# A change to a kernel

A Trainium2 kernel in raw Bass. Each change is traced through the code before it is run; then its result is given, and at the end why.

## The inputs

From the reference program:

~~~python
D_MODEL = 1024
BATCH = 1
SEQ = 256
DEPTH = 2
GRID_W = 64
CTX_LEN = 256
MLA_HEADS = 8
QK_NOPE = 64
QK_ROPE = 32
V_DIM = 64
Q_LORA = 256
KV_LORA = 128
Q_BLOCK = 128
ROPE_BASE = 10000.0
ATTN_SCALE = (QK_NOPE + QK_ROPE) ** -0.5
ATTN_W = MLA_HEADS * V_DIM
POOL_WINDOWS = (2, 4, 8, 16)
POOL_GROUPS = 4
POOL_W = D_MODEL // 2
POOL_GC = POOL_W // POOL_GROUPS
IN_W = Q_LORA + KV_LORA + QK_ROPE + POOL_W
IN_SPLITS = (Q_LORA, Q_LORA + KV_LORA, Q_LORA + KV_LORA + QK_ROPE)
MIX_W = ATTN_W + POOL_W
FNET_GROUPS = 4
FNET_GC = D_MODEL // FNET_GROUPS
D_FF_DENSE = 2816
N_EXPERTS = 8
TOP_K = 2
D_FF_EXPERT = 3584
N_EVEN = (DEPTH + 1) // 2
N_ODD = DEPTH // 2
EPS = 1e-6
kernel_name = "hybrid_mla_pool_fnet_moe_prefix_dit"
_drawn_inputs = setup_inputs
def setup_inputs(seed: int = 0) -> dict:
    key = jax.random.key(seed)
    ks = iter(jax.random.split(key, 32))
    D = D_MODEL
    HQ = MLA_HEADS * (QK_NOPE + QK_ROPE)
    HKV = MLA_HEADS * (QK_NOPE + V_DIM)
    def nrm(shape, scale):
        return jax.random.normal(next(ks), shape, jnp.float32) * scale
    return {
        "x": nrm((BATCH, SEQ, D), 1.0),
        "c": nrm((BATCH, D), 1.0),
        "ctx": nrm((BATCH, CTX_LEN, D), 1.0),
        "c_ctx": nrm((D,), 1.0),
        "ada_w": nrm((DEPTH, D, 6 * D), 0.5 * D ** -0.5),
        "ada_b": nrm((DEPTH, 6 * D), 0.02),
        "norm_mix_g": 1.0 + nrm((DEPTH, D), 0.02),
        "norm_ffn_g": 1.0 + nrm((DEPTH, D), 0.02),
        "mix_in_w": nrm((N_EVEN, D, IN_W), D ** -0.5),
        "cq_norm_g": 1.0 + nrm((N_EVEN, Q_LORA), 0.02),
        "ckv_norm_g": 1.0 + nrm((N_EVEN, KV_LORA), 0.02),
        "w_uq": nrm((N_EVEN, Q_LORA, HQ), Q_LORA ** -0.5),
        "w_ukv": nrm((N_EVEN, KV_LORA, HKV), KV_LORA ** -0.5),
        "pool_w": nrm((N_EVEN, POOL_GROUPS, POOL_GC, POOL_GC), POOL_GC ** -0.5),
        "pool_scale": 1.0 + nrm((N_EVEN, POOL_W), 0.02),
        "mix_out_w": nrm((N_EVEN, MIX_W, D), MIX_W ** -0.5),
        "ffn_w1": nrm((N_EVEN, D, D_FF_DENSE), D ** -0.5),
        "ffn_w3": nrm((N_EVEN, D, D_FF_DENSE), D ** -0.5),
        "ffn_w2": nrm((N_EVEN, D_FF_DENSE, D), D_FF_DENSE ** -0.5),
        "fnet_out_w": nrm((N_ODD, D, D), D ** -0.5),
        "router_w": nrm((N_ODD, D, N_EXPERTS), D ** -0.5),
        "moe_w1": nrm((N_ODD, N_EXPERTS, D, D_FF_EXPERT), D ** -0.5),
        "moe_w3": nrm((N_ODD, N_EXPERTS, D, D_FF_EXPERT), D ** -0.5),
        "moe_w2": nrm((N_ODD, N_EXPERTS, D_FF_EXPERT, D), D_FF_EXPERT ** -0.5),
        "final_g": 1.0 + nrm((D,), 0.02),
    }
def setup_inputs(seed=0):
    import zlib
    import numpy as np
    out = dict(_drawn_inputs(seed))
    spreads = {}
    factors = {'ctx': 4.238,
     'norm_mix_g': 6.921,
     'norm_ffn_g': 4.216,
     'cq_norm_g': 8.0,
     'ckv_norm_g': 8.0,
     'pool_scale': 6.458,
     'final_g': 2.851}
    for name, (base, spread) in spreads.items():
        noise = np.random.default_rng([zlib.crc32(name.encode()), seed]).standard_normal(out[name].shape)
        drawn = base * np.exp(spread * noise) if base else spread * noise
        out[name] = __import__('jax').numpy.asarray(drawn.astype(out[name].dtype))
    for name, factor in factors.items():
        out[name] = (out[name] * factor).astype(out[name].dtype)
    return out
~~~

## The kernel

This version passes the check below. Parts that the changes do not touch are left out, as marked.

~~~python
import math
from contextlib import ExitStack
import numpy as np
import concourse.bass as bass
from concourse import mybir
F32 = mybir.dt.float32
F32R = mybir.dt.float32r
I32 = mybir.dt.int32
ALU = mybir.AluOpType
ACT = mybir.ActivationFunctionType
AX_X = mybir.AxisListType.X
P = 128
D = 1024
KD = D // P
T = 256
TC = 256
TA = T + TC
GRID_W = 64
HEADS, NOPE, ROPE, VD = 8, 64, 32, 64
QK = NOPE + ROPE
Q_LORA, KV_LORA = 256, 128
WINDOWS = (2, 4, 8, 16)
NG = 4
# ... lines 24 to 31 left out
CAP = 96
# ... lines 33 to 35 left out
UNIT_SLOTS = 3
PIECE = 2048
PIECE_SLOTS = 14
RING = PIECE_SLOTS * PIECE
SCRATCH = UNIT_SLOTS * UNIT
# ... lines 41 to 44 left out
MIXER_BUFFERS = 3
PRODUCTS = ((0, 0), (0, 1), (1, 0))
# ... lines 47 to 116 left out
def build(nc, vec_d, con_d, rope_d, x_d, ctx_d, ada_d, mixa_d, mixb_d, attn_d, mixout_d, ffn_d,
          dft_d, fnet_d, router_d, moe_d, out_d):
    ctx = ExitStack()
    with ctx:
        def sb(name, cols, dt=F32):
            return ctx.enter_context(nc.sbuf_tensor(name, [P, cols], dt))
        def sem(name):
            return ctx.enter_context(nc.semaphore(name))
        ring = sb("ring", RING)
        split = sb("split", 6 * PIECE + 2 * KD * CAP + 2 * 4 * CAP, F32R)
# ... lines 127 to 129 left out
        ada = sb("ada", 2 * 96)
        moda = sb("moda", 5 * KD)
# ... lines 132 to 136 left out
        bank = [ctx.enter_context(nc.psum_tensor(f"bank{b}", [P, 512], F32)) for b in range(8)]
        def view(t, at, *dims):
            n = int(np.prod(dims))
            v = t[:, at:at + n]
            if len(dims) == 2:
                return v.rearrange("p (a b) -> p a b", a=dims[0])
            if len(dims) == 3:
                return v.rearrange("p (a b c) -> p a b c", a=dims[0], b=dims[1])
            return v
        def C(name):
            return con[:, CON[name][0]:CON[name][1]]
        def V(name):
            return vec[:, VEC[name][0]:VEC[name][1]]
        x = view(xT, 0, KD, T)
        cond = view(condp, 0, KD, 32)
        scratch = SCRATCH
        square = view(ring, scratch, KD, TA)
        keys = view(ring, scratch, HEADS, TA)
        h_all = view(ring, scratch + 4096, KD, TA)
        values = view(ring, scratch + 4096, 4, HEADS * VD)
        probs = view(ring, scratch + 6144, 4, TA)
        ctxT = view(ring, scratch + 8192, KD, TC)
        queries = view(ring, scratch + 8192, HEADS, T)
# ... lines 160 to 166 stand in the diff
        krT = view(ring, scratch + 15360, TA)
        ada_rows = view(ring, scratch + 15872, 512)
        square_l = view(ring, scratch, KD, T)
        h = view(ring, scratch + 4096, KD, T)
        gate_tmp = view(ring, scratch + 6144, 2, 2, T)
        hidden_tmp = view(ring, scratch + 7168, 2, T)
# ... lines 173 to 188 left out
        rank_at = view(work, 4736, 2, TABLE)
        gate_at = view(work, 4800, 2, TABLE)
        assert TABLE == 32 and 3072 + 2 * NG * PADDED == 5248
        high_d = view(split, 0, SPLITS_DENSE, PIECE)
# ... lines 193 to 198 stand in the diff
        high_e = [view(split, 2 * n * PIECE, PIECE) for n in range(SPLITS)]
        low_e = [view(split, (2 * n + 1) * PIECE, PIECE) for n in range(SPLITS)]
        x_parts = view(split, 6 * PIECE, 2, KD, CAP)
        hidden_e_parts = view(split, 6 * PIECE + 2 * KD * CAP, 2, 4, CAP)
        def plain(ap):
            return ap.bitcast(F32)
# ... lines 205 to 207 left out
        unit_free = [sem(f"unit_free{i}") for i in range(UNIT_SLOTS)]
        piece_in = [sem(f"piece_in{i}") for i in range(PIECE_SLOTS)]
        scratch_free = sem("scratch_free")
        cond_ready = sem("cond_ready")
        rows_ready, rows_taken, ada_ready, ada_taken = (
            sem("rows_ready"), sem("rows_taken"), sem("ada_ready"), sem("ada_taken"))
        rows_zero = sem("rows_zero")
# ... lines 215 to 221 stand in the diff
        lora_squared, lora_mean, lora_root, lora_ready = (
            sem("lora_squared"), sem("lora_mean"), sem("lora_root"), sem("lora_ready"))
        prep_ready, prep_act, prep_dve = sem("prep_ready"), sem("prep_act"), sem("prep_dve")
        kr_roped, kr_spread, pooled = sem("kr_roped"), sem("kr_spread"), sem("pooled")
        scores_ready, max_ready, exp_ready, probs_ready = (
            sem("scores_ready"), sem("max_ready"), sem("exp_ready"), sem("probs_ready"))
        probsT_ready, probsT_taken = sem("probsT_ready"), sem("probsT_taken")
        pv_ready, pv_taken = sem("pv_ready"), sem("pv_taken")
        pool_ready, pool_taken = sem("pool_ready"), sem("pool_taken")
        proj_ready, residual = sem("proj_ready"), sem("residual")
# ... lines 232 to 234 left out
        mixer_high, mixer_low, mixer_used = sem("mixer_high"), sem("mixer_low"), sem("mixer_used")
# ... lines 236 to 253 left out
        units, first_unit = [], {}
        def add(name, src, cols):
# ... lines 256 to 260 left out
        for part in range(1):
# ... lines 262 to 264 left out
        for part in (1, 2, 3):
# ... lines 266 to 282 left out
        def unit_slot(n):
            return n % UNIT_SLOTS
        def unit_wait(eng, n):
            eng.wait_ge(unit_in[unit_slot(n)], 16 * (n // UNIT_SLOTS + 1))
        def rows_of(run):
            return rstd[:, T:TA] if run == 6 else ada_rows[:, 0:P * len(RUNS[run][1])]
        def piece_view(n):
            u = first_unit[f"ffn{n // 2}"]
            return view(ring, unit_slot(u) * UNIT + (n % 2) * PIECE, PIECE)
        last_slots = [unit_slot(len(units) - n) for n in (3, 2, 1)]
        SLOT_ORDER = [7, 10, 11, 12, 9, 13] + [2 * u + n for u in last_slots for n in range(2)] + [6, 8]
# ... lines 294 to 301 stand in the diff
            mixer_pieces += [(u, k, cols, MIXER_AT[name] + 2048 * (n % MIXER_BUFFERS))
                             for n, (u, k, cols) in enumerate(pieces)]
        def mixer_source(m):
            u, k, cols, _ = mixer_pieces[m]
            return view(ring, unit_slot(u) * UNIT + k * cols, 2 * cols)
        def mixer_part(m, n):
            _, _, cols, at = mixer_pieces[m]
            return view(split, at + 1024 * n, 2 * cols)
# ... lines 310 to 313 left out
        MIX_BANKS, FFN_BANKS, FNET_BANKS = (0, 1, 4, 5), (4, 5, 6, 7), (2, 3, 4, 5)
        RUNS = [(part, (0, 1, 2, 3), 6, 7) for part in range(4)] + [(4, (0, 1, 2, 3), 2, 3), (5, (0, 1), 0, 1), (5, (2, 3), 7, 7)]
# ... lines 316 to 323 left out
        ITEMS = [(hd, q) for hd in range(HEADS) for q in range(2)]
# ... lines 325 to 330 left out
        def _(sp):
            def unit_load(n):
                src, cols = units[n]
                s = unit_slot(n)
                if n >= UNIT_SLOTS:
                    sp.wait_ge(unit_free[s], n // UNIT_SLOTS)
                sp.dma_start(ring[:, s * UNIT:s * UNIT + cols], src).then_inc(unit_in[s], 16)
            def slot_free(q):
# ... lines 339 to 345 left out
                elif slot < 2 * UNIT_SLOTS:
                    sp.wait_ge(unit_free[slot // 2], unit_uses[slot // 2])
# ... lines 348 to 384 left out
            sp.dma_start(out_d, view(ring, 0, KD * T)).then_inc(stored, 16)
            sp.wait_ge(stored, 16)
        @block.gpsimd
        def _(pool):
            n_step = [0]
            def link(ins):
                n_step[0] += 1
                ins.then_inc(pool_step, 1)
                pool.wait_ge(pool_step, n_step[0])
# ... lines 394 to 406 left out
            for g, w in enumerate(WINDOWS):
# ... lines 408 to 412 left out
                nc.gpsimd.tensor_tensor(at, at, pool0[:, g, PAD:PAD + T], ALU.subtract).then_inc(pooled, 1)
        @block.scalar
        def _(act):
            act.wait_ge(vec_in, 16)
            act.wait_ge(rows_zero, 2)
            nc.scalar.activation(cond[:, :, 0:2], V("cond").rearrange("p (a b) -> p a b", a=KD), ACT.Silu).then_inc(cond_ready, 1)
            act.wait_ge(x_in, 16)
            nc.scalar.activation(square[:, :, 0:T], x, ACT.Square).then_inc(squared, 1)
# ... lines 421 to 426 stand in the diff
            def shifts(done, target, halves):
                for k in range(KD):
                    for n, (lo, shift) in enumerate(halves):
                        act.wait_ge(scaled, done + k * len(halves) + n + 1)
                        nc.scalar.activation(target[:, k, lo:lo + T], target[:, k, lo:lo + T], ACT.Identity,
                                             bias=shift(k)).then_inc(h_ready, 1)
            def adac(layer, part, k, who=0):
# ... lines 434 to 450 stand in the diff
            nc.scalar.activation(rstd[:, 0:T], bank[0][:, 0:T], ACT.Sqrt, bias=C("eps"),
                                 scale=float(D) / Q_LORA).then_inc(lora_root, 1)
            nc.scalar.activation(lora_sq[:, 1, :], bank[1][:, :], ACT.Sqrt, bias=C("eps"),
                                 scale=float(D) / KV_LORA).then_inc(lora_root, 1)
            for n, (kind, p) in enumerate(PREP):
# ... lines 456 to 459 left out
                if kind == "q":
                    nc.scalar.activation(queries[0:QK, 2 * p:2 * p + 2, :],
                                         b[0:QK, :].rearrange("p (a b) -> p a b", a=2), ACT.Copy).then_inc(prep_act, 1)
                elif kind == "k":
                    nc.scalar.activation(keys[0:NOPE, 2 * p, :], b[0:NOPE, :], ACT.Copy)
                    nc.scalar.activation(keys[0:NOPE, 2 * p + 1, :], b[NOPE:P, :], ACT.Copy).then_inc(prep_act, 1)
                else:
                    nc.scalar.activation(values[:, p, :], b[:, :], ACT.Copy).then_inc(prep_act, 1)
                if (kind, p) == ("q", 3):
                    act.wait_ge(kr_roped, 1)
                    for hd in range(HEADS):
                        nc.scalar.activation(keys[NOPE:QK, hd, :], krT[NOPE:QK, :], ACT.Copy).then_inc(kr_spread, 1)
            act.wait_ge(pooled, NG)
            def turn_probs(n):
                hd, q = ITEMS[n]
                act.wait_ge(probsT_ready, n + 1)
                if hd >= 2:
                    act.wait_ge(pv_ready, hd - 1)
                nc.scalar.activation(probsT[:, hd % 2, :, q * P:(q + 1) * P],
                                     bank[3 + n % 2][:, :].rearrange("p (a b) -> p a b", a=4), ACT.Copy).then_inc(probsT_taken, 1)
            for n in range(len(ITEMS)):
# ... lines 481 to 483 left out
                if n >= 4:
                    act.wait_ge(probsT_ready, n - 3)
                nc.scalar.activation(probs[:, n % 4, :], bank[n % 3][:, :], ACT.Exp, bias=small[:, 32 + n:33 + n],
# ... lines 487 to 502 stand in the diff
                    nc.scalar.activation(square_l[:, k, :], x[:, k, :], ACT.Square).then_inc(squared, 1)
            squares(0)
            root(1, bank[6][:, 0:T])
            act.wait_ge(ada_taken, 2)
            for k in range(KD):
                act.wait_ge(scaled, 16 + k + 1)
                nc.scalar.activation(h_parts[:, 0, k, :], h[:, k, :], ACT.Identity, bias=adac(0, 3, k)).then_inc(h_high, 1)
            for q in range(len(DENSE)):
                if q % 2 == 0:
                    unit_wait(act, first_unit[f"ffn{q // 2}"])
                if q >= SPLITS_DENSE:
                    act.wait_ge(used, q - SPLITS_DENSE + 1)
                nc.scalar.activation(high_d[:, q % SPLITS_DENSE, :], piece_view(q), ACT.Copy).then_inc(high_ready, 1)
# ... lines 516 to 522 left out
                if done >= 0 and DENSE[done][0] == "w3":
# ... lines 524 to 527 left out
                    nc.scalar.activation(hidden_parts[g % 2][:, 0], hidden_tmp, ACT.Copy).then_inc(hidden_high, 1)
# ... lines 529 to 532 left out
            unit_wait(act, first_unit["dft"])
            nc.scalar.activation(rows_parts[0], dft_rows, ACT.Copy).then_inc(rows_high, 1)
            for f in range(8):
                act.wait_ge(spec_ready, f + 1)
                nc.scalar.activation(spectrum[0][:, f // NG, f % NG, :], bank[2 + f % 4][:, :], ACT.Copy).then_inc(spec_high, 1)
            for f in range(4):
                act.wait_ge(four_ready, f + 1)
                nc.scalar.activation(fourier[0][:, 2 * f:2 * f + 2, :],
                                     bank[(6, 7, 0, 1)[f]][:, :].rearrange("p (a b) -> p a b", a=2), ACT.Copy).then_inc(four_high, 1)
            mixer_highs("fnet")
            def make_high(i, q):
                act.wait_ge(piece_in[q % PIECE_SLOTS], 16 * (PIECES // PIECE_SLOTS) * i + 16 * (q // PIECE_SLOTS + 1))
                nc.scalar.activation(high_e[q % SPLITS], landed(q), ACT.Copy).then_inc(e_high, 1)
# ... lines 546 to 559 left out
            def take_gathered(i):
                act.wait_ge(gathered, i + 1)
                for n in range(2):
                    ins = nc.scalar.activation(x_parts[:, 0, 4 * n:4 * n + 4, :],
                                               bank[5 + n][:, 0:4 * CAP].rearrange("p (a b) -> p a b", a=4), ACT.Copy)
                ins.then_inc(x_high, 1)
            def take_y(done):
                act.wait_ge(e_used, PIECES * done)
                nc.scalar.activation(y_tok[:, 0:512], bank[2][0:CAP, :], ACT.Copy).then_inc(y_act, 1)
            def hidden_top(i, b):
# ... lines 570 to 572 left out
                nc.scalar.activation(hidden_e_parts[:, 0], bank[4][:, 0:4 * CAP].rearrange("p (a b) -> p a b", a=4),
                                     ACT.Copy).then_inc(e_hidden_high, 1)
            def expert(i):
                first = isinstance(i, int)
                for q in range(PIECES):
# ... lines 578 to 592 left out
                    if q == 28:
                        act.wait_ge(spread_turned, i + 1)
                        nc.scalar.activation(spread, bank[7][0:CAP, 0:T], ACT.Copy).then_inc(spread_taken, 1)
# ... lines 596 to 606 left out
        @block.vector
        def _(dve):
            n_step = [0]
            def link(ins):
# ... lines 611 to 616 stand in the diff
                    ada[:, at - 1:at - 1 + 2 * KD].rearrange("p (a b) -> p a b", b=2)[:, :, 1]
                link(nc.vector.scalar_tensor_tensor(out=moda[:, slot * KD:(slot + 1) * KD], in0=scale, scalar=1.0,
                                                    in1=V(name)[:, lo:lo + KD], op0=ALU.add, op1=ALU.mult))
            def take_rows(run):
# ... lines 621 to 625 left out
            def take_ada(run):
                dve.wait_ge(ada_ready, run + 1)
                part, us, _, b = RUNS[run]
                at, n = 96 * (part // PARTS) + 32 * (part % PARTS) + 8 * us[0], 8 * len(us)
                turned = bank[b][:, 0:16 * n].rearrange("p (a b) -> p a b", b=32)
                for who in range(2):
                    out = ada[:, at:at + n].rearrange("p (a b) -> p a b", b=2)[:, :, who]
                    ins = nc.vector.tensor_tensor(out, turned[:, :, who], V("ada_b")[:, at // 2:(at + n) // 2], ALU.add)
                ins.then_inc(ada_taken, 1)
                dve.wait_ge(ada_taken, run + 1)
            def reciprocal(stage, n):
                dve.wait_ge(root_ready, stage + 1)
                link(nc.vector.reciprocal(rstd[:, 0:n], rstd[:, 0:n]))
            def scale(source, target, slot, lo=0):
                for k in range(KD):
# ... lines 641 to 663 stand in the diff
                                                   op0=ALU.mult, op1=ALU.add).then_inc(residual, 1)
            dve.wait_ge(vec_in, 16)
            reciprocal(0, TA)
            for k in range(KD):
                for n, source in enumerate((x, ctxT)):
                    nc.vector.tensor_tensor(h_all[:, k, n * T:(n + 1) * T], source[:, k, :],
                                            rstd[:, n * T:(n + 1) * T], ALU.mult).then_inc(scaled, 1)
            take_rows(0)
            take_ada(0)
            modulation(0, "mix_g", 0, 0, 1)
            modulation(1, "mix_g", 0, 0, 1, who=1)
# ... lines 675 to 683 stand in the diff
            nc.vector.tensor_copy(krT[0:QK, :], bank[5][0:QK, :]).then_inc(kv_taken, 1)
            dve.wait_ge(cq_taken, 1)
            dve.wait_ge(kv_taken, 2)
            dve.wait_ge(lora_root, 2)
            link(nc.vector.reciprocal(rstd[:, 0:T], rstd[:, 0:T]))
            for k in range(2):
                nc.vector.scalar_tensor_tensor(out=cqT[:, k, :], in0=cqT[:, k, :], scalar=V("cq_g")[:, k:k + 1],
                                               in1=rstd[:, 0:T], op0=ALU.mult, op1=ALU.mult).then_inc(lora_ready, 1)
            link(nc.vector.reciprocal(lora_sq[:, 1, :], lora_sq[:, 1, :]))
            nc.vector.scalar_tensor_tensor(out=ckvT, in0=ckvT, scalar=V("ckv_g"), in1=lora_sq[:, 1, :],
                                           op0=ALU.mult, op1=ALU.mult).then_inc(lora_ready, 1)
# ... lines 695 to 706 left out
            for n, (kind, p) in enumerate(PREP):
# ... lines 708 to 711 left out
                if kind == "kr":
                    ins = roped(lambda c: krT[NOPE:QK, 0:T], b, rope_tmp, 1)
                    ins.then_inc(kr_roped, 1)
                    dve.wait_ge(kr_roped, 1)
                    nc.vector.memset(small[:, 30:31], 0.0).then_inc(prep_dve, 1)
                else:
                    roped(lambda c: queries[NOPE:QK, 2 * p + c, :], b, rope_tmp, 2).then_inc(prep_dve, 1)
                    dve.wait_ge(prep_dve, PREP_BY[:n + 1].count("dve"))
            take_rows(1)
            def attended(hd):
                dve.wait_ge(pv_ready, hd + 1)
# ... lines 723 to 729 stand in the diff
                nc.vector.tensor_scalar(probs[:, n % 4, :], probs[:, n % 4, :], small[:, 48 + n:49 + n], None,
                                        ALU.mult).then_inc(probs_ready, 1)
            for n in range(len(ITEMS)):
                if n >= 5 and n % 2:
# ... lines 734 to 736 left out
                nc.vector.tensor_scalar(small[:, 32 + n:33 + n], small[:, 32 + n:33 + n], -SCALE, None,
                                        ALU.mult).then_inc(max_ready, 1)
# ... lines 739 to 742 left out
            normalised(len(ITEMS) - 1)
            for hd in range(6, HEADS):
                attended(hd)
# ... lines 746 to 752 stand in the diff
                                               in1=rstd[:, 0:T], op0=ALU.mult, op1=ALU.mult).then_inc(scaled, 1)
            dve.wait_ge(scaled, 16 + KD)
            for k in range(KD):
                dve.wait_ge(h_high, k + 1)
                at = 2 * (KD * 3 + k)
                nc.vector.scalar_tensor_tensor(out=h_parts[:, 1, k, :], in0=h[:, k, :], scalar=ada[:, at:at + 1],
                                               in1=plain(h_parts[:, 0, k, :]), op0=ALU.add, op1=ALU.subtract).then_inc(h_low, 1)
            for q in range(len(DENSE)):
                coming = q - SPLITS_DENSE
                if coming >= 0 and DENSE[coming][0] == "w3":
# ... lines 763 to 768 left out
                    nc.vector.tensor_tensor(hidden_tmp, gate_tmp[:, g % 2],
                                            bank[1][:, :].rearrange("p (a b) -> p a b", a=2),
                                            ALU.mult).then_inc(hidden_ready, 1)
                dve.wait_ge(high_ready, q + 1)
                nc.vector.tensor_tensor(low_d[:, q % SPLITS_DENSE, :], piece_view(q), plain(high_d[:, q % SPLITS_DENSE, :]),
                                        ALU.subtract).then_inc(low_ready, 1)
                if q % 2 or q == len(DENSE) - 1:
                    u = first_unit[f"ffn{q // 2}"]
                    dve.wait_ge(low_ready, q + 1)
                    dve.sem_inc(unit_free[unit_slot(u)], 1)
                if coming >= 0 and DENSE[coming][0] == "w3":
                    dve.wait_ge(hidden_high, g + 1)
                    nc.vector.tensor_tensor(hidden_parts[g % 2][:, 1], hidden_tmp, plain(hidden_parts[g % 2][:, 0]),
                                            ALU.subtract).then_inc(hidden_low, 1)
# ... lines 783 to 787 left out
            add_projected(None, FFN_BANKS, 0, 5)
            reciprocal(2, T)
            scale(x, h, 3)
# ... lines 791 to 798 stand in the diff
                dve.wait_ge(spec_high, f + 1)
                rest(bank[2 + f % 4][:, :], [p[:, f // NG, f % NG, :] for p in spectrum]).then_inc(spec_low, 1)
            for f in range(4):
                dve.wait_ge(four_high, f + 1)
                rest(bank[(6, 7, 0, 1)[f]][:, :].rearrange("p (a b) -> p a b", a=2),
                     [p[:, 2 * f:2 * f + 2, :] for p in fourier]).then_inc(four_low, 1)
            mixer_lows("fnet")
            def make_low(i, q):
                dve.wait_ge(e_high, PIECES * i + (q + 1))
# ... lines 808 to 814 stand in the diff
            dve.wait_ge(logits_turned, 1)
            def cols(at, n):
                return small[:, at:at + n]
            def eights(at):
                return cols(at, 16).rearrange("p (a b) -> p a b", a=2)
# ... lines 820 to 838 left out
            nc.vector.tensor_scalar(mask_all, mask, float(D), None, ALU.mult).then_inc(mask_ready, 1)
            nc.vector.tensor_tensor(cols(64, 2), top2[:, :, 0], top1[:, :, 0], ALU.subtract).then_inc(gap_ready, 1)
# ... lines 841 to 869 left out
            def picks(i, target, sem_out, gated):
                for t in range(2):
                    if gated:
                        ins = nc.vector.tensor_scalar(target[:, t, :], C("iota"), rank_at[:, t, bass.ds(i, 1)],
                                                      gate_at[:, t, bass.ds(i, 1)], ALU.is_equal, ALU.mult)
                    else:
                        ins = nc.vector.tensor_scalar(target[:, t, :], C("iota"), rank_at[:, t, bass.ds(i, 1)], None,
                                                      ALU.is_equal)
                ins.then_inc(sem_out, 1)
            def take_gathered(i):
                dve.wait_ge(x_high, i + 1)
                for n in range(2):
                    ins = nc.vector.tensor_tensor(x_parts[:, 1, 4 * n:4 * n + 4, :],
# ... lines 883 to 888 left out
            def add_part(pair, last_turn=False):
                for k in (2 * pair, 2 * pair + 1):
                    at = 96 + 2 * (KD * 5 + k)
                    ins = nc.vector.scalar_tensor_tensor(out=x[:, k, :], in0=bank[5 + pair % 3][:, (k % 2) * T:(k % 2) * T + T],
# ... lines 893 to 944 left out
            for k in range(KD):
                nc.vector.scalar_tensor_tensor(out=o[:, k, :], in0=x[:, k, :], scalar=V("final_g")[:, k:k + 1],
                                               in1=rstd[:, 0:T], op0=ALU.mult, op1=ALU.mult).then_inc(out_ready, 1)
        @block.tensor
        def _(pe):
            mm = nc.tensor.matmul
            def unit(n, cols):
                s = unit_slot(n)
                return view(ring, s * UNIT, KD, cols)
            def ada_unit(part, u):
                n, run = first_unit[f"ada{part}_{u}"], RUN_OF[part, u]
                unit_wait(pe, n)
# ... lines 957 to 964 left out
                pe.wait_ge(ada_done, 4 * part + u + 1)
                pe.sem_inc(unit_free[unit_slot(n)], 1)
                if u == RUNS[run][1][-1]:
                    pe.sem_inc(rows_ready, 1)
# ... lines 969 to 976 left out
            def mean(stage, before, source, out):
                for k in range(KD):
                    if stage:
# ... lines 980 to 1001 stand in the diff
                    parts = [mixer_part(m, part).rearrange("p (a b) -> p a b", a=2) for part in range(2)]
                    pe.wait_ge(mixer_high, m + 1)
                    for left, right in PRODUCTS:
                        if left == 1:
                            pe.wait_ge(mixer_low, m + 1)
                        for j in range(4):
                            c = 4 * n + j
                            for k in range(2):
                                last = mm(bank[banks[c // 2]][:, (c % 2) * T:(c % 2) * T + T], parts[left][:, k, j * P:(j + 1) * P],
                                          source[right][:, k0 + k, :],
                                          start=((left, right) == PRODUCTS[0] and k0 + k == 0 and c % 2 == 0),
                                          stop=((left, right) == PRODUCTS[-1] and k0 + k == KD - 1), skip_group_check=True)
# ... lines 1014 to 1020 stand in the diff
            pe.wait_ge(squared, 2)
            mean(0, 0, square, bank[0][:, :])
# ... lines 1023 to 1058 stand in the diff
            last.then_inc(lora_mean, 1)
            pe.wait_ge(mixa_taken, 2)
            mm(bank[1][:, :], C("mean"), lora_sq[:, 1, :], start=True, stop=True).then_inc(lora_mean, 1)
            for u in range(2):
                ada_unit(1, u)
            pe.wait_ge(attn_in, 16)
            pe.wait_ge(kv_taken, 2)
            for n, (kind, p) in enumerate(PREP):
# ... lines 1067 to 1072 left out
                elif kind == "q":
# ... lines 1074 to 1076 left out
                    for j in range(2):
                        hd = 2 * p + j
# ... lines 1079 to 1104 left out
            def attend(hd):
                pe.wait_ge(probsT_taken, 2 * hd + 2)
                if hd >= 1:
                    pe.wait_ge(pv_taken, hd)
                lo = (hd % 2) * VD
# ... lines 1110 to 1133 left out
            pe.wait_ge(pooled, NG)
            pe.wait_ge(probsT_taken, len(ITEMS))
            for g, wnd in enumerate(WINDOWS):
                src = (pool1 if g % 2 == 0 else pool2)[:, g, PAD - wnd // 2:PAD - wnd // 2 + T]
                last = mm(bank[3 + g // 2][:, (g % 2) * T:(g % 2) * T + T], pool_w[:, g, :], src, start=True, stop=True)
                if g % 2:
# ... lines 1140 to 1146 stand in the diff
            for q, (kind, g) in enumerate(DENSE):
                high, low = (view(split, n * PIECE + (q % SPLITS_DENSE) * PIECE, PIECE) for n in (0, SPLITS_DENSE))
                pe.wait_ge(high_ready, q + 1)
                if kind == "w2":
# ... lines 1151 to 1155 left out
                for n, (w, right) in enumerate(((high, 0), (high, 1), (low, 0))):
# ... lines 1157 to 1166 left out
                    else:
                        w = w.rearrange("p (a b) -> p a b", a=KD)
                        for j in range(2):
                            for k in range(KD):
                                if q == 0 and n < 2 and j == 0:
                                    pe.wait_ge(h_low if n else h_high, k + 1)
                                last = mm(bank[kind == "w3"][:, j * T:(j + 1) * T],
                                          w[:, k, j * P:(j + 1) * P], h_parts[:, right, k, :],
                                          start=(n == 0 and j == 0 and k == 0), stop=(n == 2 and k == KD - 1),
                                          skip_group_check=True)
# ... lines 1177 to 1187 left out
            unit_wait(pe, u)
# ... lines 1189 to 1200 left out
            pe.sem_inc(unit_free[unit_slot(u)], 1)
            pe.wait_ge(ada_taken, 6)
            for c in range(KD):
                n = 0
                for part in range(2):
                    for t in range(2):
                        at = part * GC + (c % 2) * P
                        for left, right in PRODUCTS:
                            last = mm(bank[(6, 7, 0, 1)[c // 2]][:, (c % 2) * T:(c % 2) * T + T],
                                      spectrum[left][:, t, c // 2, at:at + P], rows_parts[right][:, part, t, :],
                                      start=(n == 0), stop=(n == 11))
                            n += 1
# ... lines 1213 to 1219 stand in the diff
            pe.wait_ge(router_in, 16)
            for k in range(KD):
                pe.wait_ge(h_ready, KD + k + 1)
                last = mm(bank[4][0:EXPERTS, 0:T], router[:, k, :], h[:, k, :], start=(k == 0), stop=(k == KD - 1))
# ... lines 1224 to 1235 left out
            pe.sem_inc(scratch_free, 1)
# ... lines 1237 to 1239 left out
            mm(bank[5][:, 8:16], C("mean"), all0, start=False, stop=True).then_inc(rank_ready, 1)
            mm(bank[4][:, 0:8], C("mean"), all0, start=True, stop=False)
            mm(bank[4][:, 0:8], C("mean"), all1, start=False, stop=True).then_inc(counts_ready, 1)
# ... lines 1243 to 1377 left out
~~~

## The check

Each version is built for the chip and then run in the instruction-level simulator with its race detector on. The run must end, and the outputs must be finite and agree with the reference within bounds. A version can fail by a data race, a semaphore race, a deadlock, NaN or inf, wrong values, a read of memory that it has not written, or a refusal by the build. The simulator fills memory that was never written with NaN and refuses most reads of bytes that still belong to an earlier tile. The race detector takes semaphore waits and drains, with what follows from them, as order. Queue order serves between TensorE's matmuls and transposes, except in the row-tile case below; on another engine it does not order a compute instruction's write after an earlier compute instruction's read, whatever the distance. It also counts as data races, when nothing orders them, two engines on one PSUM bank and 32-partition quadrant, reads included; two matmuls from different row tiles of one tiling mode into one bank and quadrant; and two Pool instructions in which different Q7 cores both read or both write the same 16 partitions, the cores being counted from each operand's start partition. A wait on an engine's compute instruction covers its earlier compute instructions. Most reads of SBUF or PSUM bytes last written under another tensor's name are refused, padding included.

## Change 1, to the kernel above

~~~diff
--- before.py
+++ after.py
@@ -160,7 +160,7 @@
         lora_sq = view(ring, scratch + 10240, 2, 512)
         rope_tmp = view(ring, scratch + 10240, 512)
         probsT = view(ring, scratch + 10240, 2, 4, T)
-        mixed = view(ring, scratch + 12288, KD, T)
+        h_plain = view(ring, scratch, KD, TA)
         pool0 = view(ring, scratch + 12288, NG, PADDED)
         cqT = view(ring, scratch + 14336, 2, T)
         ckvT = view(ring, scratch + 14848, TA)
@@ -193,6 +193,8 @@
         low_d = view(split, SPLITS_DENSE * PIECE, SPLITS_DENSE, PIECE)
         h_parts = view(split, 4 * PIECE, 2, KD, T)
         hidden_parts = [view(split, 6 * PIECE + n * 2 * 2 * T, 2, 2, T) for n in range(2)]
+        h_in = [view(split, n * 4096, KD, TA) for n in range(2)]
+        mixed = [view(split, 8192 + n * KD * T, KD, T) for n in range(2)]
         spectrum = [view(split, n * 4096, 2, NG, 2 * GC) for n in range(2)]
         rows_parts = [view(split, 8192 + n * 4 * T, 2, 2, T) for n in range(2)]
         fourier = [view(split, 10240 + n * KD * T, KD, T) for n in range(2)]
@@ -215,7 +217,7 @@
         h_high, h_low = sem("h_high"), sem("h_low")
         squared, mean_ready, root_ready = sem("squared"), sem("mean_ready"), sem("root_ready")
         scaled, h_ready = sem("scaled"), sem("h_ready")
-        gain_ready, h_latent, h_context = sem("gain_ready"), sem("h_latent"), sem("h_context")
+        gain_ready, in_high, in_low, pool_high = sem("gain_ready"), sem("in_high"), sem("in_low"), sem("pool_high")
         pads_zero = sem("pads_zero")
         mixa_ready, mixa_taken = sem("mixa_ready"), sem("mixa_taken")
         mixb_ready, cq_taken, kv_taken = sem("mixb_ready"), sem("cq_taken"), sem("kv_taken")
@@ -294,8 +296,11 @@
         assert sorted(SLOT_ORDER) == list(range(PIECE_SLOTS))
         PIECES_AFTER = {first_unit[f"ffn{n}"]: (q,) for q, n in enumerate((8, 10, 12, 14))}
         PIECES_AFTER[first_unit["fnet"] + 1] = (4, 5)
-        MIXER = {"fnet": [(first_unit["fnet"] + n, k, 512) for n in range(2) for k in range(0, KD, 2)]}
-        MIXER_AT = {"fnet": 4096}
+        MIXER = {"mixin": [(first_unit[name], k, cols) for name, cols in (("mixa", 512), ("mixb", 416))
+                           for k in range(0, KD, 2)]}
+        for name in ("mixout", "fnet"):
+            MIXER[name] = [(first_unit[name] + n, k, 512) for n in range(2) for k in range(0, KD, 2)]
+        MIXER_AT = {"mixin": 8192, "mixout": 0, "fnet": 4096}
         mixer_pieces, first_piece = [], {}
         for name, pieces in MIXER.items():
             first_piece[name] = len(mixer_pieces)
@@ -421,6 +426,12 @@
             act.wait_ge(ctx_in, 16)
             nc.scalar.activation(square[:, :, T:TA], ctxT, ACT.Square).then_inc(squared, 1)
             act.wait_ge(con_in, 16)
+            def mixer_highs(name, lo=0, hi=None):
+                for m in range(first_piece[name] + lo, first_piece[name] + (len(MIXER[name]) if hi is None else hi)):
+                    if m - first_piece[name] >= MIXER_BUFFERS:
+                        act.wait_ge(mixer_used, m - MIXER_BUFFERS + 1)
+                    unit_wait(act, mixer_pieces[m][0])
+                    nc.scalar.activation(mixer_part(m, 0), mixer_source(m), ACT.Copy).then_inc(mixer_high, 1)
             def root(stage, source):
                 act.wait_ge(mean_ready, stage + 1)
                 nc.scalar.activation(rstd[:, 0:source.shape[-1]], source, ACT.Sqrt, bias=C("eps")).then_inc(root_ready, 1)
@@ -434,17 +445,25 @@
                 at = 96 * layer + 2 * (KD * part + k) + who
                 return ada[:, at:at + 1]
             root(0, bank[0][:, :])
+            mixer_highs("mixin", 0, MIXER_BUFFERS)
             act.wait_ge(scaled, 2 * KD)
             act.wait_ge(gain_ready, 1)
             for k in range(KD):
-                nc.scalar.activation(h_all[:, k, T:TA], h_all[:, k, T:TA], ACT.Identity, bias=adac(0, 0, k, 1),
-                                     scale=moda[:, KD + k:KD + k + 1]).then_inc(h_context, 1)
+                for n in range(2):
+                    ins = nc.scalar.activation(h_in[0][:, k, n * T:(n + 1) * T], h_all[:, k, n * T:(n + 1) * T], ACT.Identity,
+                                               bias=adac(0, 0, k, n), scale=moda[:, n * KD + k:n * KD + k + 1])
+                ins.then_inc(in_high, 1)
+            mixer_highs("mixin", MIXER_BUFFERS, 7)
             act.wait_ge(pads_zero, 2)
             for n in range(2):
-                act.wait_ge(mixa_ready, n + 1)
+                if n:
+                    act.wait_ge(mixer_used, 4)
+                else:
+                    act.wait_ge(mixa_ready, 1)
                 nc.scalar.activation(pool0[:, 2 * n:2 * n + 2, PAD:PAD + T],
                                      bank[1 + n][:, :].rearrange("p (a b) -> p a b", a=2), ACT.Copy).then_inc(mixa_taken, 1)
-            act.wait_ge(mixb_ready, 2)
+            mixer_highs("mixin", 7)
+            act.wait_ge(mixer_used, 8)
             nc.scalar.activation(lora_sq[:, 0, :], bank[3][:, :], ACT.Square).then_inc(lora_squared, 1)
             nc.scalar.activation(lora_sq[:, 1, :], bank[4][:, :], ACT.Square).then_inc(lora_squared, 1)
             act.wait_ge(lora_mean, 2)
@@ -487,16 +506,12 @@
                                      scale=SCALE, accum_out=small[:, 48 + n:49 + n]).then_inc(exp_ready, 1)
             for n in range(len(ITEMS) - 3, len(ITEMS)):
                 turn_probs(n)
+            mixer_highs("mixout", 0, MIXER_BUFFERS)
             for g in range(NG):
                 act.wait_ge(pool_ready, g // 2 + 1)
-                nc.scalar.activation(mixed[:, NG + g, :], bank[3 + g // 2][:, (g % 2) * T:(g % 2) * T + T], ACT.Copy,
-                                     scale=V("pool_scale")[:, g:g + 1]).then_inc(pool_taken, 1)
-            def mixer_highs(name, lo=0, hi=None):
-                for m in range(first_piece[name] + lo, first_piece[name] + (len(MIXER[name]) if hi is None else hi)):
-                    if m - first_piece[name] >= MIXER_BUFFERS:
-                        act.wait_ge(mixer_used, m - MIXER_BUFFERS + 1)
-                    unit_wait(act, mixer_pieces[m][0])
-                    nc.scalar.activation(mixer_part(m, 0), mixer_source(m), ACT.Copy).then_inc(mixer_high, 1)
+                nc.scalar.activation(mixed[0][:, NG + g, :], bank[3 + g // 2][:, (g % 2) * T:(g % 2) * T + T], ACT.Copy,
+                                     scale=V("pool_scale")[:, g:g + 1]).then_inc(pool_high, 1)
+            mixer_highs("mixout", MIXER_BUFFERS)
             def squares(need):
                 for k in range(KD):
                     act.wait_ge(residual, need + k + 1)
@@ -611,6 +626,17 @@
                 n_step[0] += 1
                 ins.then_inc(dve_step, 1)
                 dve.wait_ge(dve_step, n_step[0])
+            def rest(source, parts):
+                return nc.vector.tensor_tensor(parts[1], source, plain(parts[0]), ALU.subtract)
+            def mixer_lows(name, lo=0, hi=None):
+                for m in range(first_piece[name] + lo, first_piece[name] + (len(MIXER[name]) if hi is None else hi)):
+                    dve.wait_ge(mixer_high, m + 1)
+                    nc.vector.tensor_tensor(mixer_part(m, 1), mixer_source(m), plain(mixer_part(m, 0)),
+                                            ALU.subtract).then_inc(mixer_low, 1)
+                    u = mixer_pieces[m][0]
+                    if m + 1 == len(mixer_pieces) or mixer_pieces[m + 1][0] != u:
+                        dve.wait_ge(mixer_low, m + 1)
+                        dve.sem_inc(unit_free[unit_slot(u)], 1)
             def modulation(slot, name, lo, layer, part, who=0):
                 at = 96 * layer + 2 * KD * part + who
                 scale = ada[:, at:at + 2 * KD - who].rearrange("p (a b) -> p a b", b=2)[:, :, 0] if who == 0 else \
@@ -641,23 +667,12 @@
                     nc.vector.scalar_tensor_tensor(out=target[:, k, lo:lo + T], in0=source[:, k, :],
                                                    scalar=moda[:, slot * KD + k:slot * KD + k + 1],
                                                    in1=rstd[:, lo:lo + T], op0=ALU.mult, op1=ALU.mult).then_inc(scaled, 1)
-            def mixer_lows(name, lo=0, hi=None):
-                for m in range(first_piece[name] + lo, first_piece[name] + (len(MIXER[name]) if hi is None else hi)):
-                    dve.wait_ge(mixer_high, m + 1)
-                    nc.vector.tensor_tensor(mixer_part(m, 1), mixer_source(m), plain(mixer_part(m, 0)),
-                                            ALU.subtract).then_inc(mixer_low, 1)
-                    u = mixer_pieces[m][0]
-                    if m + 1 == len(mixer_pieces) or mixer_pieces[m + 1][0] != u:
-                        dve.wait_ge(mixer_low, m + 1)
-                        dve.sem_inc(unit_free[unit_slot(u)], 1)
-            def add_projected(n, banks, layer, part):
+            def add_projected(name, banks, layer, part):
                 for k in range(KD):
-                    if k % 2 == 0 and n == 0:
-                        dve.wait_ge(proj_ready, k // 2 + 1)
-                    if k % 4 == 0 and n == 1:
-                        dve.wait_ge(proj_ready, 4 + k // 4 + 1)
-                    if k % 4 == 2 and n == 1:
-                        dve.wait_ge(mixer_used, first_piece["fnet"] + 4 * (k // 4 + 1))
+                    if name and k % 4 == 0:
+                        dve.wait_ge(proj_ready, 2 * (name == "fnet") + k // 4 + 1)
+                    elif name and k % 4 == 2:
+                        dve.wait_ge(mixer_used, first_piece[name] + 4 * (k // 4 + 1))
                     at = 96 * layer + 2 * (KD * part + k)
                     nc.vector.scalar_tensor_tensor(out=x[:, k, :], in0=bank[banks[k // 2]][:, (k % 2) * T:(k % 2) * T + T],
                                                    scalar=ada[:, at:at + 1], in1=x[:, k, :],
@@ -675,9 +690,16 @@
             nc.vector.memset(small[:, 29:30], 0.0).then_inc(gain_ready, 1)
             dve.wait_ge(scaled, 2 * KD)
             for k in range(KD):
-                nc.vector.tensor_scalar(h_all[:, k, 0:T], h_all[:, k, 0:T], moda[:, k:k + 1], ada[:, 2 * k:2 * k + 1],
-                                        ALU.mult, ALU.add).then_inc(h_latent, 1)
-            dve.wait_ge(mixb_ready, 3)
+                for n in range(2):
+                    link(nc.vector.tensor_scalar(h_plain[:, k, n * T:(n + 1) * T], h_all[:, k, n * T:(n + 1) * T],
+                                                 moda[:, n * KD + k:n * KD + k + 1], ada[:, 2 * k + n:2 * k + n + 1],
+                                                 ALU.mult, ALU.add))
+                dve.wait_ge(in_high, k + 1)
+                rest(h_plain[:, k, :], [p[:, k, :] for p in h_in]).then_inc(in_low, 1)
+                if k % 2:
+                    mixer_lows("mixin", k // 2, k // 2 + 1)
+            mixer_lows("mixin", 4)
+            dve.wait_ge(mixer_used, 8)
             dve.wait_ge(lora_squared, 2)
             nc.vector.tensor_copy(cqT, bank[3][:, :].rearrange("p (a b) -> p a b", a=2)).then_inc(cq_taken, 1)
             nc.vector.tensor_copy(ckvT, bank[4][:, :]).then_inc(kv_taken, 1)
@@ -723,7 +745,9 @@
                 if hd == 0:
                     dve.wait_ge(pooled, NG)
                 lo = (hd % 2) * VD
-                nc.vector.tensor_copy(mixed[lo:lo + VD, hd // 2, :], bank[5][lo:lo + VD, 0:T]).then_inc(pv_taken, 1)
+                parts = [p[lo:lo + VD, hd // 2, :] for p in mixed]
+                link(nc.vector.tensor_copy(parts[0], bank[5][lo:lo + VD, 0:T]))
+                rest(bank[5][lo:lo + VD, 0:T], parts).then_inc(pv_taken, 1)
             def normalised(n):
                 dve.wait_ge(exp_ready, n + 1)
                 link(nc.vector.reciprocal(small[:, 48 + n:49 + n], small[:, 48 + n:49 + n]))
@@ -746,7 +770,13 @@
             take_ada(3)
             modulation(2, "ffn_g", 0, 0, 4)
             modulation(3, "mix_g", KD, 1, 1)
-            add_projected(0, MIX_BANKS, 0, 2)
+            for g in range(NG):
+                dve.wait_ge(pool_high, g + 1)
+                nc.vector.scalar_tensor_tensor(out=mixed[1][:, NG + g, :], in0=bank[3 + g // 2][:, (g % 2) * T:(g % 2) * T + T],
+                                               scalar=V("pool_scale")[:, g:g + 1], in1=plain(mixed[0][:, NG + g, :]),
+                                               op0=ALU.mult, op1=ALU.subtract).then_inc(pool_taken, 1)
+            mixer_lows("mixout")
+            add_projected("mixout", MIX_BANKS, 0, 2)
             reciprocal(1, T)
             for k in range(KD):
                 nc.vector.scalar_tensor_tensor(out=h[:, k, :], in0=x[:, k, :], scalar=moda[:, 2 * KD + k:2 * KD + k + 1],
@@ -791,8 +821,6 @@
             take_rows(5)
             take_ada(5)
             modulation(4, "ffn_g", KD, 1, 4)
-            def rest(source, parts):
-                return nc.vector.tensor_tensor(parts[1], source, plain(parts[0]), ALU.subtract)
             dve.wait_ge(rows_high, 1)
             rest(dft_rows, rows_parts).then_inc(rows_low, 1)
             for f in range(8):
@@ -808,7 +836,7 @@
                 nc.vector.tensor_tensor(low_e[q % SPLITS], landed(q), plain(high_e[q % SPLITS]),
                                         ALU.subtract).then_inc(e_low, 1)
             make_low(0, 0)
-            add_projected(1, FNET_BANKS, 1, 2)
+            add_projected("fnet", FNET_BANKS, 1, 2)
             reciprocal(3, T)
             scale(x, h, 4)
             take_rows(6)
@@ -980,22 +1008,7 @@
                         pe.wait_ge(squared, before + k + 1)
                     last = mm(out, C("mean"), source[:, k, :], start=(k == 0), stop=(k == KD - 1))
                 last.then_inc(mean_ready, 1)
-            def project(name, source, banks, ready_sem):
-                for n in range(2):
-                    u = first_unit[name] + n
-                    unit_wait(pe, u)
-                    w = unit(u, 512)
-                    for j in range(4):
-                        c = 4 * n + j
-                        for k in range(KD):
-                            last = mm(bank[banks[c // 2]][:, (c % 2) * T:(c % 2) * T + T], w[:, k, j * P:(j + 1) * P],
-                                      source[:, k, :], start=(k == 0), stop=(k == KD - 1))
-                        if c % 2:
-                            last.then_inc(ready_sem, 1)
-                    ready_count[0] += 2
-                    pe.wait_ge(ready_sem, ready_count[0])
-                    pe.sem_inc(unit_free[unit_slot(u)], 1)
-            def project_parts(name, source, banks):
+            def project(name, source, banks):
                 for m in range(first_piece[name], first_piece[name] + len(MIXER[name])):
                     u, k0, cols, _ = mixer_pieces[m]
                     n = u - first_unit[name]
@@ -1014,7 +1027,6 @@
                             if (left, right) == PRODUCTS[-1] and k0 == KD - 2 and j == 1:
                                 last.then_inc(proj_ready, 1)
                     last.then_inc(mixer_used, 1)
-            ready_count = [0]
             pe.wait_ge(con_in, 16)
             pe.wait_ge(cond_ready, 1)
             ada_unit(0, 0)
@@ -1023,36 +1035,28 @@
             for u in range(1, 4):
                 ada_unit(0, u)
             ada_turn(0)
-            u = first_unit["mixa"]
-            unit_wait(pe, u)
-            w = unit(u, 512)
-            for c in range(4):
-                for k in range(KD):
-                    if c == 0:
-                        pe.wait_ge(h_latent, k + 1)
-                    last = mm(bank[1 + c // 2][:, (c % 2) * T:(c % 2) * T + T], w[:, k, c * P:(c + 1) * P],
-                              h_all[:, k, 0:T], start=(k == 0), stop=(k == KD - 1))
-                if c % 2:
-                    last.then_inc(mixa_ready, 1)
-            pe.wait_ge(mixa_ready, 2)
-            pe.sem_inc(unit_free[unit_slot(u)], 1)
-            u = first_unit["mixb"]
-            unit_wait(pe, u)
-            w = unit(u, 416)
-            for c in range(2):
-                for k in range(KD):
-                    last = mm(bank[3][:, c * T:c * T + T], w[:, k, c * P:(c + 1) * P], h_all[:, k, 0:T],
-                              start=(k == 0), stop=(k == KD - 1))
-            last.then_inc(mixb_ready, 1)
-            pe.wait_ge(h_context, KD)
-            for k in range(KD):
-                last = mm(bank[4][:, :], w[:, k, 256:384], h_all[:, k, :], start=(k == 0), stop=(k == KD - 1))
-            last.then_inc(mixb_ready, 1)
-            for k in range(KD):
-                last = mm(bank[5][0:QK, :], w[:, k, 320:416], h_all[:, k, :], start=(k == 0), stop=(k == KD - 1))
-            last.then_inc(mixb_ready, 1)
-            pe.wait_ge(mixb_ready, 3)
-            pe.sem_inc(unit_free[unit_slot(u)], 1)
+            for m in range(len(MIXER["mixin"])):
+                u, k0, cols, _ = mixer_pieces[m]
+                parts = [mixer_part(m, part).rearrange("p (a b) -> p a b", a=2) for part in range(2)]
+                if m < 4:
+                    outs = [(bank[1 + j // 2][:, (j % 2) * T:(j % 2) * T + T], j * P, (j + 1) * P, T, j % 2 == 0) for j in range(4)]
+                else:
+                    outs = [(bank[3][:, j * T:j * T + T], j * P, (j + 1) * P, T, j == 0) for j in range(2)] \
+                        + [(bank[4][:, :], 256, 384, TA, True), (bank[5][0:QK, :], 320, 416, TA, True)]
+                pe.wait_ge(mixer_high, m + 1)
+                for left, right in PRODUCTS:
+                    if left == 1:
+                        pe.wait_ge(mixer_low, m + 1)
+                    elif m < 4:
+                        pe.wait_ge(in_low if right else in_high, k0 + 2)
+                    for j, (out, lo, hi, n, opens) in enumerate(outs):
+                        for k in range(2):
+                            last = mm(out, parts[left][:, k, lo:hi], h_in[right][:, k0 + k, 0:n],
+                                      start=((left, right) == PRODUCTS[0] and k0 + k == 0 and opens),
+                                      stop=((left, right) == PRODUCTS[-1] and k0 + k == KD - 1), skip_group_check=True)
+                        if m == 3 and j == 1 and (left, right) == PRODUCTS[-1]:
+                            last.then_inc(mixa_ready, 1)
+                last.then_inc(mixer_used, 1)
             pe.wait_ge(lora_squared, 2)
             for k in range(2):
                 last = mm(bank[0][:, 0:T], C("mean"), lora_sq[:, 0, k * T:(k + 1) * T], start=(k == 0), stop=(k == 1))
@@ -1140,7 +1144,7 @@
                     last.then_inc(pool_ready, 1)
             pe.wait_ge(pool_taken, NG)
             pe.wait_ge(pv_taken, HEADS)
-            project("mixout", mixed, MIX_BANKS, proj_ready)
+            project("mixout", mixed, MIX_BANKS)
             mean(1, 2, square_l, bank[6][:, 0:T])
             for u in range(2):
                 ada_unit(4, u)
@@ -1213,7 +1217,7 @@
                 if c % 2:
                     last.then_inc(four_ready, 1)
             pe.wait_ge(four_low, 4)
-            project_parts("fnet", fourier, FNET_BANKS)
+            project("fnet", fourier, FNET_BANKS)
             mean(3, 2 + 2 * KD, square_l, bank[6][:, 0:T])
             for u in range(2, 4):
                 ada_unit(5, u)
~~~

### Trace

1. Hunks in order.
 - 160: `mixed` leaves the ring; `h_plain` is added at scratch+0..4096.
 - 193: `h_in` at split 0..8192; `mixed` pair at split 8192..12288.
 - 215: `in_high`, `in_low`, `pool_high` replace `h_latent`, `h_context`.
 - 294: piece tables for "mixin" (buffers from 8192) and "mixout" (from 0) join "fnet" (4096).
 - 421–450: ACT makes high weight pieces and `h_in[0]`; its waits become `mixer_used` 4 and 8.
 - 487: ACT writes `mixed[0]` from banks 3 and 4, incrementing `pool_high`; `mixer_highs` moves up.
 - 611–663: `rest` and `mixer_lows` move up; `add_projected` takes names.
 - 675: DVE makes `h_plain`, `h_in[1]` and low pieces.
 - 723, 746: DVE makes low halves of `mixed` from bank 5 and banks 3, 4; `pool_taken` moves to DVE.
 - 980–1058, 1140, 1213: PE runs three products per piece; one `project` remains.

2. Space. The split tensor has 6*2048 + 2*8*96 + 2*4*96 = 14592 columns. Mixin buffers end at 8192 + 3*2048 = 14336, `h_in` at 8192, `mixed` at 12288, and mixout buffers at 6144. All fit, and no tensor grows.

3. Does `h_plain` overwrite `square` while PE still reads it? DVE reaches `h_plain` after `reciprocal(0, TA)`, which waits `root_ready` 1. ACT's `root(0, ...)` waits `mean_ready` 1, attached to the last matmul reading `square`. That chain orders the write. `h_all` starts at scratch+4096, exactly where `h_plain` ends.

4. Can mixin pieces deadlock? ACT makes pieces 0–2, then all eight `in_high`, then piece 3 after `mixer_used` 1. DVE at k=1 gives `in_low` 2 and low piece 0, and PE piece 0 needs `in_high` 2, `in_low` 2, `mixer_low` 1. So `mixer_used` 1 arrives and piece 3 follows. DVE at k=7 waits `mixer_high` 4, which ACT then gives. Pieces 4, 5, 6 wait `mixer_used` 2, 3, 4, all reachable. Before piece 7 ACT waits `mixa_ready` 1 and `mixer_used` 4, both from PE piece 3, whose inputs are already in motion. Piece 7 waits `mixer_used` 5; PE piece 4 needs only `mixer_low` 5. No cycle shows.

5. Is a low buffer rewritten while PE reads it? `mixer_part(3, 1)` reuses piece 0's buffer. DVE waits `mixer_high` 4, whose ACT producer follows `mixer_used` 1 on piece 0's last matmul. The wait on `mixer_high` carries that order to DVE.

6. Mixin banks. Pieces 0–3 write banks 1 and 2; pieces 4–7 write 3, 4 and 5. `mixa_ready` rises at j=1 of the last product of piece 3, when bank 1 is complete and only bank 2 remains. ACT reads bank 1 after that and bank 2 after `mixer_used` 4. Both reads are kept away from the writer. The `start` flags open each bank once: columns 256 on find cleared bits and overwrite, as the Trainium skill's PSUM page says of matmuls without the first flag.

7. Banks 3 and 4 afterwards. ACT squares both after `mixer_used` 8, and DVE copies them after both `mixer_used` 8 and `lora_squared` 2. ACT's reads are finished when DVE begins.

8. Freed units. Formerly PE incremented `unit_free` for mixa, mixb and mixout; now `mixer_lows` does so when the next piece has another unit, after `mixer_low` m+1. DVE had waited on `mixer_high`, so ACT's read of the unit is finished too. One increment per unit remains.

9. Reuse of split. `mixed` (8192..12288) covers mixin buffers, and mixout buffers (0..6144) cover `h_in`. ACT waited `mixer_used` 8 before `lora_sq`, and DVE waited the same, so PE's reads are over. Later `h_parts` and `high_d` writes follow `scaled` 17 and up, behind DVE's wait for `mixer_used` 16 in `add_projected`. These overlaps are ordered.

10. `attended`: `link(...)` completes the `tensor_copy` to `parts[0]` before `rest` reads it. Both read bank 5 on DVE, and `pv_taken` rises on the second, so PE cannot refill early. One PSUM input each; legal.

11. The pooled half. PE writes g=0 and g=1 to `bank[3]`, columns 0:256 and 256:512, and g=2 and g=3 to `bank[4]`; `pool_ready` rises once per bank. ACT loops:
 - `act.wait_ge(pool_ready, g // 2 + 1)`, then an ACTIVATE reading `bank[3 + g // 2]`, `.then_inc(pool_high, 1)`.

 DVE loops:
 - `dve.wait_ge(pool_high, g + 1)`, then `scalar_tensor_tensor` with `in0=bank[3 + g // 2]`.

 First trip: ACT reads bank 3 columns 0:256 and `pool_high` becomes 1. DVE is released to read those columns. ACT's second trip needs `pool_ready` 1, which already holds, so it reads bank 3 columns 256:512 with no wait on DVE. Both cover all 128 partitions.

12. Does anything order ACT g=1 against DVE g=0? From ACT to DVE the only signal in this stretch is `pool_high`, and DVE g=0 asks for 1, which g=0 satisfies. From DVE to ACT, `pool_taken` is waited on by PE only, and ACT's next such wait is `mixer_used` 9 after all four reads. The code before it on DVE (`take_ada(3)`, `modulation`) touches nothing ACT signals after g=1. So the two reads are unordered. The same holds for g=3 against DVE g=2 in bank 4.

13. Do disjoint columns or two reads excuse it? The Trainium skill's PSUM page states that ScalarE and VectorE reading one bank and quadrant together collide, even at disjoint columns. The check counts reads as well. The spectrum and Fourier loops use a separate bank for each neighbouring f, so they do not show this shape; here two groups share a bank.

14. Remaining places. `proj_ready` now counts 2 for mixout, and fnet waits 3 and 4 through `2 * (name == "fnet") + k // 4 + 1`; consistent. DVE reads `banks[0]` while PE finishes `banks[1]`, then waits `mixer_used` 12 and 16 for the odd banks. ACT's mixout pieces 11 and up wait `mixer_used` 9, after `pool_high` has reached 4, so PE is not starved. SP's full load order lies partly in left-out lines and cannot be confirmed.

15. Weighing. Addresses, counts and the mixin handshake hold on the printed lines. The fault is the ACT read of bank 3 for g=1 against the DVE read for g=0, unordered on every schedule, and met before mixout projects. A PSUM bank conflict is the forecast.

Verdict before the run: it fails with a data race (chance of passing: 7 in 100).

### Result

The version failed with a data race.

~~~text
PsumBankConflict: PSUM bank conflict (core 0): DVE READ(bank3) and the earlier Activation READ(bank3) both use PSUM bank 3, partitions 0-31, and nothing orders them: the earlier instruction is Activation instruction #95 and engine DVE is only synchronized with Activation instructions through #94.
Prior Instruction I-1193 : ACT Activation wait:S[pool_ready]>=1 out=[dt.float32r@split_set+9472:[[14592, 128], [1, 256]]] in=[dt.float32@bank3_set+256:[[512, 128], [1, 256]], 0, dt.float32@vec_set+44:[[159, 128], [1, 1]], 0] func=ActivationFunctionType.Copy  update:S[pool_high]++1
Current Instruction I-2339 : DVE TensorScalarPtr wait:S[pool_high]>=1 out=[dt.float32r@split_set+11264:[[14592, 128], [1, 256]]] in=[dt.float32@bank3_set:[[512, 128], [1, 256]], dt.float32@vec_set+43:[[159, 128], [1, 1]], dt.float32@split_set+9216:[[14592, 128], [1, 256]]] op0=AluOpType.mult reverse0=False op1=AluOpType.subtract reverse1=False apply_transpose=False is_tensor_scalar_addr=False is_scalar_tensor_tensor=True is_tensor_tensor_scan=False negate_second_output=False  update:S[pool_taken]++1
~~~

## Trying a fix

Steps 11 and 12 found this fault: Activation instruction #95 is the g=1 read of bank 3, while the DVE read at `pool_high` 1 is covered only through #94. DVE must wait until both ACT reads of the bank are counted, for bank 4 likewise.

~~~diff
--- before.py
+++ after.py
@@ -772,5 +772,5 @@
             modulation(3, "mix_g", KD, 1, 1)
             for g in range(NG):
-                dve.wait_ge(pool_high, g + 1)
+                dve.wait_ge(pool_high, 2 * (g // 2) + 2)
                 nc.vector.scalar_tensor_tensor(out=mixed[1][:, NG + g, :], in0=bank[3 + g // 2][:, (g % 2) * T:(g % 2) * T + T],
                                                scalar=V("pool_scale")[:, g:g + 1], in1=plain(mixed[0][:, NG + g, :]),
~~~

DVE now asks for `pool_high` 2 before either read of bank 3 and 4 before either read of bank 4, so both ACT reads of a bank come first. ACT's four reads wait only on `pool_ready`, so no cycle arises, and `pool_high` still reaches 4. PE still writes bank 4 only after `pool_taken` 4. No address changes. The remaining risk is a second fault in lines left out, likely around freed units or the load order. Chance of passing: 85 in 100.

The patched version passed the check.

The run confirms that the bank 3 conflict is gone and that no second fault was behind it; the patched version was not run on a chip. The patch cures the fault: both ACT reads of a bank now precede either DVE read there. It gives up the overlap of ACT's g=1 and g=3 reads with DVE's g=0 and g=2 work. That DVE must wait for both reads is too strict: holding ACT's g=1 read until `pool_taken` 1, and its g=3 read until `pool_taken` 3, would order the same pairs the other way round; this was not run. The bank 4 half was not tested alone. The printed lines show no other place to mend.

## Why change 1 failed

The rule comes from the Trainium skill's PSUM page and the check alike: two engines on one bank and 32-partition quadrant need an order, reads and disjoint columns included. Before the change, ACT alone read banks 3 and 4 in this stretch. Where the reads overlap, a chip would be harmed: the page measures ScalarE-read against VectorE-read as `PSUM_COLLISION`, with mostly wrong data.

The trace in hindsight. The forecast before the run was right. Steps 11 and 12 decided it, and step 13 gave the rule; all three hold.

The failing run confirms the bank 3 pair of step 12. The bank 4 pair follows from the same lines, but the message does not name it. The pass of the patched version, in the simulator, also bears out steps 4 to 10 on deadlock, banks and reuse of split, and settles for that run the SP load order that step 14 left open.

To carry over. When a second engine begins reading a PSUM bank that another engine reads in several instructions, check every pair of their accesses that share a 32-partition quadrant of that bank. Each pair needs an order, in either direction; a wait that counts only the read producing the second engine's operand leaves the other engine's later reads open unless something holds them back.
